# A change to a kernel

A Trainium2 kernel in raw Bass for eight cores. Each change is traced through the code before it is run; then its result is given, and at the end why.

## The inputs

From the reference program:

~~~python
D_MODEL = 1024
BATCH = 1
SEQ = 512
DEPTH = 1
CHUNK = 64
Q_BLOCK = 128
HEAD_DIM = 64
N_HEADS_FOX = D_MODEL // (2 * HEAD_DIM)
N_HEADS_DIFF = D_MODEL // (2 * HEAD_DIM)
FOX_WIDTH = N_HEADS_FOX * HEAD_DIM
DIFF_WIDTH = N_HEADS_DIFF * HEAD_DIM
MIX_WIDTH = FOX_WIDTH + DIFF_WIDTH
DIFF_HALF = HEAD_DIM // 2
IN_PROJ_WIDTH = 3 * FOX_WIDTH + N_HEADS_FOX + 3 * DIFF_WIDTH
REL_BUCKETS = 32
REL_MAX_DIST = 128
PLE_DIM = 256
PEER_HEADS = 8
PEER_N_KEYS = 128
PEER_N_EXPERTS = PEER_N_KEYS * PEER_N_KEYS
PEER_KEY_DIM = 256
PEER_TOPK = 16
PEER_TOKEN_BLOCK = 128
EPS = 1e-6
NEG_INF = -1e30
kernel_name = "fox_diffattn_peer_hybrid_layer"
_drawn_inputs = setup_inputs
def setup_inputs(seed: int = 0) -> dict:
    key = jax.random.key(seed)
    ks = jax.random.split(key, 32)
    nrm = lambda k, shape, scale: jax.random.normal(k, shape, jnp.float32) * scale
    gain = lambda k, shape: 1.0 + 0.1 * jax.random.normal(k, shape, jnp.float32)
    return {
        "x": nrm(ks[0], (BATCH, SEQ, D_MODEL), 1.0),
        "p": nrm(ks[1], (DEPTH, BATCH, SEQ, PLE_DIM), 1.0),
        "mix_norm": gain(ks[2], (DEPTH, D_MODEL)),
        "w_in": nrm(ks[3], (DEPTH, D_MODEL, IN_PROJ_WIDTH), D_MODEL ** -0.5),
        "b_f": 3.0 + 0.5 * jax.random.normal(ks[4], (DEPTH, N_HEADS_FOX), jnp.float32),
        "fox_q_gain": gain(ks[5], (DEPTH, HEAD_DIM)),
        "fox_k_gain": gain(ks[6], (DEPTH, HEAD_DIM)),
        "diff_q_gain": gain(ks[7], (DEPTH, DIFF_HALF)),
        "diff_k_gain": gain(ks[8], (DEPTH, DIFF_HALF)),
        "lambda_q1": nrm(ks[9], (DEPTH, DIFF_HALF), 0.1),
        "lambda_k1": nrm(ks[10], (DEPTH, DIFF_HALF), 0.1),
        "lambda_q2": nrm(ks[11], (DEPTH, DIFF_HALF), 0.1),
        "lambda_k2": nrm(ks[12], (DEPTH, DIFF_HALF), 0.1),
        "diff_sub_gain": gain(ks[13], (DEPTH, HEAD_DIM)),
        "rel_bias_table": nrm(ks[14], (REL_BUCKETS, N_HEADS_DIFF), 0.5),
        "w_out": nrm(ks[15], (DEPTH, MIX_WIDTH, D_MODEL), MIX_WIDTH ** -0.5),
        "peer_norm": gain(ks[16], (DEPTH, D_MODEL)),
        "peer_w_query": nrm(ks[17], (DEPTH, D_MODEL, PEER_HEADS * PEER_KEY_DIM), D_MODEL ** -0.5),
        "peer_sub_keys": nrm(ks[18], (DEPTH, PEER_HEADS, 2, PEER_N_KEYS, PEER_KEY_DIM // 2),
                             (PEER_KEY_DIM // 2) ** -0.5),
        "peer_expert_in": nrm(ks[19], (DEPTH, PEER_N_EXPERTS, D_MODEL), D_MODEL ** -0.5),
        "peer_expert_out": nrm(ks[20], (DEPTH, PEER_N_EXPERTS, D_MODEL), 0.5),
        "ple_norm": gain(ks[21], (DEPTH, D_MODEL)),
        "ple_w_gate": nrm(ks[22], (DEPTH, D_MODEL, D_MODEL), D_MODEL ** -0.5),
        "ple_w_proj": nrm(ks[23], (DEPTH, PLE_DIM, D_MODEL), PLE_DIM ** -0.5),
    }
def setup_inputs(seed=0):
    import zlib
    import numpy as np
    out = dict(_drawn_inputs(seed))
    spreads = {}
    factors = {'lambda_q2': 3.573, 'ple_norm': 3.442}
    for name, (base, spread) in spreads.items():
        noise = np.random.default_rng([zlib.crc32(name.encode()), seed]).standard_normal(out[name].shape)
        drawn = base * np.exp(spread * noise) if base else spread * noise
        out[name] = __import__('jax').numpy.asarray(drawn.astype(out[name].dtype))
    for name, factor in factors.items():
        out[name] = (out[name] * factor).astype(out[name].dtype)
    return out
~~~

## The kernel

This version passes the check below. Parts that the changes do not touch are left out, as marked.

~~~python
from contextlib import ExitStack
import numpy as np
import concourse.bass as bass
from concourse import mybir
ALU = mybir.AluOpType
ACT = mybir.ActivationFunctionType
AX_X = mybir.AxisListType.X
F32 = mybir.dt.float32
F32R = mybir.dt.float32r
U32 = mybir.dt.uint32
CORES = 8
P = 128
SEQ = 512
HALF_SEQ = SEQ // 2
D = 1024
OWN = SEQ // CORES
HALF_D = D // 2
GROUPS = 2
GROUP = OWN // GROUPS
QUARTERS = P // GROUP
QUARTER_D = D // QUARTERS
TILES = SEQ // P
OWN_TILE = TILES
CHUNKS = D // P
# ... lines 25 to 27 left out
PAIRS = HEADS // 2
FOURS = HEADS // QUARTERS
# ... lines 30 to 39 left out
STEPS = HEADS // 2
ROUNDS = HEADS // QUARTERS
# ... lines 42 to 49 stand in the diff
LAMBDA_INIT = 0.2
K_UNIT = TILES
VF_UNIT = TILES + 2 * PAIRS
UNITS = VF_UNIT + TILES
EARLY_UNITS = VF_UNIT + TILES // 2
BLOCKS = 16
K_BLOCK, VF_BLOCK = 4, 12
RAW_RING, SPLIT_RING = 3, 5
# ... lines 58 to 60 left out
GROUP_TILES = PAIRS + FOURS
S_TILES = GROUPS * GROUP_TILES
IDENT, MEAN64, SAME, IDENT2, IOTA = 0, 128, 256, 384, 448
CONST_COLS = 464
def slot(b):
    return (b - VF_BLOCK) % SPLIT_RING
def units_of_block(b):
    if b < K_BLOCK:
        return TILES - 1
    return K_UNIT + b - K_BLOCK if b < VF_BLOCK else UNITS - 1
def blocks_of_unit(u):
    if u < K_UNIT:
        return range(0, K_BLOCK)
    return [u] if u < VF_UNIT else range(VF_BLOCK, BLOCKS)
def layer(nc, x, x_tok, x_own, consts, mean_cols, own_masks, head_rows, cols, mix_row, peer_rows, lambdas, b_f,
          bucket_hot, rel_table, w_blocks, w_forget, w_q, w_out, w_query, sub_keys, experts, w_gate, w_proj, p_t, out,
          rel_rows):
    with ExitStack() as whole:
# ... lines 79 to 82 left out
        def sb(name, shape, dtype=F32):
            size = int(np.prod(shape[1:])) * 4
            t = nc.alloc_sbuf_tensor_at(name, shape, dtype, offset=at[0])
            at[0] += (size + 31) // 32 * 32
            assert at[0] <= nc.sbuf_usable_end, (name, at[0] - nc.sbuf_usable_end)
            return t
# ... lines 89 to 91 left out
            def sb(self, name, shape, dtype=F32):
                size = int(np.prod(shape[1:])) * 4
                t = nc.alloc_sbuf_tensor_at(name, shape, dtype, offset=self.at)
                self.at += (size + 31) // 32 * 32
                assert self.at <= self.end, (name, self.at - self.end)
                return t
        banks = whole.enter_context(nc.psum_tensor("banks", [P, 8, 512], F32))
# ... lines 99 to 163 left out
        k_sq = sb("k_sq", [P, SEQ])
        k_lo = nc.alloc_sbuf_tensor_at("k_lo", [P, SEQ], F32R, offset=work_at)
        k_hi = sb("k_hi", [P, SEQ], F32R)
# ... lines 167 to 195 left out
        spread = sb("spread", [P, 2, GROUP])
        n_sb = sb("n_sb", [P, QUARTER_D])
        n2T = sb("n2T", [P, GROUPS, 2, P])
        junk = sb("junk", [P, QUARTER_D])
        end = at[0]
        early = Region(att_at, k_end)
        x_sb = early.sb("x_sb", [P, TILES, D])
        early = Region(vf_at, p_at)
        tok = early.sb("tok", [P, TILES + 1, D])
        early = Region(p_at, p_end)
        x_mine = early.sb("x_mine", [P, D])
# ... lines 207 to 218 left out
        mix_gain = early.sb("mix_gain", [1, D])
# ... lines 220 to 227 left out
        late = Region(fifth_at, late_nT_at)
        w_query_of = [late.sb(f"w_query{k}", [P, CHUNKS, 2, 2 * KEY_DIM]) for k in range(2)]
        x_dup0 = late.sb("x_dup0", [P, D])
        late = Region(split_at, split_end)
        w_query_of += [late.sb(f"w_query{k}", [P, CHUNKS, 2, 2 * KEY_DIM]) for k in range(2, STEPS)]
        late = Region(late_nT_at, nT_end)
        first_ring = late.sb("first_ring", [P, FIRST_RING, 2 * D])
# ... lines 235 to 241 stand in the diff
        p_sbT = late.sb("p_sbT", [P, 2, OWN])
        x_dup1 = late.sb("x_dup1", [P, D])
        ple = late.sb("ple", [P, GROUPS, QUARTER_D])
        gate = late.sb("gate", [P, GROUPS, QUARTER_D])
        res = late.sb("res", [P, GROUPS, QUARTER_D])
# ... lines 247 to 269 left out
        k_squared, k_low, k_mean = sem("k_squared"), sem("k_low"), sem("k_mean")
# ... lines 271 to 284 left out
        gathered = [sem(f"gathered{k}") for k in range(RING)]
        last_out = sem("last_out")
        z_ready, act_ready, spread_ready, summed = (sem("z_ready"), sem("act_ready"), sem("spread_ready"),
                                                    sem("summed"))
# ... lines 289 to 291 left out
        F_BANK, Q_BANK, QT_BANK, GAIN_BANKS, REL_BANKS = 0, 1, 7, (6, 7), (2, 3)
# ... lines 293 to 301 stand in the diff
        TURNED_ORDER = (0, 2, 4, 6, 1, 3, 5, 7)
        PICKS_FROM = (0, 1, 8) + tuple(range(TOPK, PICKS, TOPK))
        SMALL_LOADS = 8
        def group_of(s):
            return s // GROUP_TILES
        def pair_of(s):
            return s % GROUP_TILES if s % GROUP_TILES < PAIRS else None
        def four_of(s):
            return s % GROUP_TILES - PAIRS
# ... lines 311 to 314 left out
        def turned_width(s):
            return P if pair_of(s) is None else OWN
        def o_cols(g, first, last):
            at_col = g * HALF_SEQ
            return slice(at_col + first * GROUP, at_col + last * GROUP)
        def w_part(lo, b):
            four, fifth = ((w_hi4, w_hi5), (w_lo4, w_lo5))[lo]
            return four[:, slot(b), :] if slot(b) < SPLIT_RING - 1 else fifth[:]
        def turned_tokens(i, q):
            return banks[:, i % 2 * 2 + q, :].rearrange("p (c t) -> p c t", t=P)
        def of_tile(part, i, q):
            return nT[:, i // 2, part, q * CHUNKS // 2:(q + 1) * CHUNKS // 2, i % 2 * P:(i % 2 + 1) * P]
        def in_halves(row):
            return row.rearrange("p (a n) -> p a n", a=2)
        def quarter(r):
# ... lines 330 to 337 stand in the diff
        with nc.Block("layer") as block:
            @block.sync
            def _(sp):
                def load_block(b):
                    if b >= RAW_RING:
                        sp.wait_ge(lo_made, b - RAW_RING + 1)
                    sp.dma_start(w_raw[:, b % RAW_RING, :], w_blocks[b]).then_inc(raw_in[b % RAW_RING], 16)
# ... lines 345 to 348 left out
                sp.dma_start(x_sb[:, 0, HALF_D:D], x[0:P, HALF_D:D]).then_inc(x_in[0], 16)
                sp.dma_start(con[:, IDENT:IDENT + P], consts[:, IDENT:IDENT + P]).then_inc(ident_in, 16)
                load_block(0)
                load_block(1)
                load_tokens(1)
                load_block(2)
                load_block(3)
# ... lines 356 to 369 left out
                load_block(K_BLOCK)
# ... lines 371 to 373 left out
                for b in range(K_BLOCK + 1, K_BLOCK + 3):
                    load_block(b)
# ... lines 376 to 379 left out
                for r in range(QUARTERS):
                    sp.dma_start(peer_row[quarter(r)], peer_rows[r].partition_broadcast(GROUP)).then_inc(late_in, 16)
                sp.dma_start(h[:].rearrange("p g n -> p (g n)"), x_own).then_inc(late_in, 16)
                sp.wait_ge(rel_moved, 16)
                sp.wait_ge(turned, 2 * TILES)
# ... lines 385 to 395 stand in the diff
                        sp.wait_ge(hot_ready, 2)
                        sp.dma_start(sk[:].rearrange("p k s c n -> p (k s c n)"), sub_keys).then_inc(sk_in, 16)
                sp.wait_ge(lo_made, BLOCKS)
# ... lines 399 to 406 left out
                sp.wait_ge(o_done, S_TILES)
# ... lines 408 to 410 left out
                for g in range(GROUPS):
                    sp.wait_ge(added, g + 1)
                    sp.dma_start(out[:, g * QUARTER_D:(g + 1) * QUARTER_D], res[:, g]).then_inc(stored, 16)
                sp.wait_ge(stored, 16 * GROUPS)
            @block.gpsimd
            def _(pool):
# ... lines 417 to 423 left out
                def low_part(b):
                    pool.wait_ge(hi_made, b + 1)
                    if b >= SPLIT_RING:
                        pool.wait_ge(proj_done, units_of_block(b - SPLIT_RING) + 1)
                    nc.gpsimd.tensor_tensor(w_part(1, b), w_raw[:, b % RAW_RING, :], w_part(0, b).bitcast(F32),
                                            ALU.subtract).then_inc(lo_made, 1)
# ... lines 430 to 434 left out
                nc.gpsimd.tensor_copy(mean_hi[:].rearrange("p m q -> p (m q)"), means).then_inc(hot_ready, 1)
# ... lines 436 to 449 stand in the diff
                            pool.wait_ge(mask_in, 32)
                        nc.gpsimd.tensor_tensor(rel_bias[:, pair], rel_bias[:, pair], d_mask[:],
                                                ALU.add).then_inc(bias_ready, 1)
                for j in range(PICKS):
                    if j in PICKS_FROM:
# ... lines 455 to 470 stand in the diff
                                                                                     axis=0)).then_inc(done, 16)
            @block.tensor
            def _(pe):
# ... lines 474 to 489 left out
                def wide_chunk(u, c):
# ... lines 491 to 506 left out
                    first, last = c == 0, c == CHUNKS - 1
# ... lines 508 to 551 left out
                def key_means(n):
                    pe.wait_ge(k_low, n + 1)
# ... lines 554 to 559 left out
                    nc.tensor.matmul(banks[:, MEAN_BANK, :], mean, k_lo[:], start=False, stop=True).then_inc(k_mean, 1)
                def tile_scores(s):
# ... lines 562 to 590 left out
                def turn_weights(s):
                    if s >= 2:
                        pe.wait_ge(pT_ready, s - 1)
                    pe.wait_ge(diag_ready, s + 1)
                    wide = turned_width(s)
                    for i in range(seen(s) // P):
                        weights_of = p_sb[:, s % P_RING, i * P:(i + 1) * P]
                        turned_to = banks[:, PT_BANKS[s % 2], i * wide:(i + 1) * wide]
                        if pair_of(s) is None:
                            t = nc.tensor.transpose(turned_to, weights_of, ident)
                        else:
                            t = nc.tensor.matmul(turned_to, weights_of, diag[:, s % 2, :], start=True, stop=True)
                    t.then_inc(pT_done, 1)
                def times_values(s):
# ... lines 605 to 647 left out
                def project_diff(g):
                    pe.wait_ge(wo_in, 16)
                    pe.wait_ge(sub_done, g + 1)
                    if g:
                        pe.wait_ge(s_max, S_TILES)
# ... lines 653 to 664 left out
                def turn_own(k):
                    if k == 1:
                        pe.wait_ge(pT_ready, S_TILES)
# ... lines 668 to 675 left out
                def query_step(k):
# ... lines 677 to 681 left out
                    else:
                        pe.wait_ge(s_max, GROUP_TILES)
# ... lines 684 to 710 left out
                def copy_tokens(g, half):
# ... lines 712 to 716 left out
                    for part in range(2):
                        r = 2 * half + part
                        if part:
                            pe.wait_ge(dup_ps, 2 * n + 1)
                        nc.tensor.matmul(banks[:, DUP_BANK, part * QUARTER_D:(part + 1) * QUARTER_D],
                                         con[quarter(r), SAME:SAME + P], n_sb[quarter(r), :], start=True,
# ... lines 723 to 726 left out
                for i, place in enumerate(((0, 3), (1, 2), (1, 5), (2, 5))):
                    after(*place, turn_tokens, i + 1)
# ... lines 729 to 732 left out
                for s in range(PAIRS):
                    after(K_UNIT + s + 2, 1, tile_scores, s)
                    after(K_UNIT + s + 2, 6, turn_weights, s)
                    after(K_UNIT + s + 3, 0, times_values, s)
                after(K_UNIT + PAIRS + 2, 5, sub_means, 0)
                for four in range(FOURS):
                    after(K_UNIT + PAIRS + 2 * four + 3, 1, tile_scores, PAIRS + four)
                    after(K_UNIT + PAIRS + 2 * four + 3, 6, turn_weights, PAIRS + four)
# ... lines 741 to 743 left out
                for u in range(EARLY_UNITS):
# ... lines 745 to 747 left out
                    for c in range(CHUNKS):
# ... lines 749 to 754 stand in the diff
                last_but_one, last = EARLY_UNITS, EARLY_UNITS + 1
                for s in range(PAIRS, GROUP_TILES):
                    times_values(s)
                more(last_but_one, range(0, 2))
# ... lines 759 to 784 stand in the diff
                project_fox(1)
                turn_own(1)
                own_mean(1)
                def embed(g):
                    pe.wait_ge(ple_in, 32)
                    pe.wait_ge(dup_out, 2 * GROUPS)
                    by_quarters(PLE_BANK, range(2), lambda c, r: w_p[:, c, columns(r)],
                                lambda c: p_sbT[:, c, g * GROUP:(g + 1) * GROUP], 0, 1, g * QUARTER_D).then_inc(ple_ps, 1)
                def gates(g, chunks):
                    pe.wait_ge(wg_in, 16)
                    pe.wait_ge(sc_out, STEPS)
                    for c in chunks:
                        pe.wait_ge(own_T, 2 * (GROUPS + g) + c % 2 + 1)
# ... lines 798 to 804 stand in the diff
                            query_step(k)
                        if j == at_pick + 1:
                            turn_query(k)
                        if j == at_pick + 2:
                            query_scores(k)
                    if j in COPY_AT:
                        copy_tokens(1, COPY_AT.index(j))
# ... lines 812 to 817 left out
                    if j in GATES_BEFORE:
                        at_chunk = 2 * (j - GATES_BEFORE[0])
                        t = gates(0, TURNED_ORDER[at_chunk:at_chunk + 2])
                        if j == GATES_BEFORE[-1]:
# ... lines 822 to 834 stand in the diff
                gates(1, TURNED_ORDER[2:]).then_inc(gate_ps, 1)
            @block.scalar
            def _(act):
                nc.scalar.preload_act_table_set("natural_log_exp_and_others")
                def high_part(b):
                    act.wait_ge(raw_in[b % RAW_RING], 16 * (b // RAW_RING) + 16)
                    if b >= SPLIT_RING:
                        act.wait_ge(proj_done, units_of_block(b - SPLIT_RING) + 1)
                    nc.scalar.copy(w_part(0, b), w_raw[:, b % RAW_RING, :]).then_inc(hi_made, 1)
                act.wait_ge(eps_ready, 1)
                def inverse_rms(i):
                    act.wait_ge(x_in[i], 16)
                    s = slice(0 if i else HALF_D, D)
# ... lines 848 to 852 left out
                    nc.scalar.activation(ln_ms[:, i:i + 1], ssq[:, i:i + 1], ACT.Ln, scale=1.0 / D,
# ... lines 854 to 866 left out
                high_part(0)
                half_high(0, 0)
                high_part(1)
                half_high(0, 1)
                inverse_rms(1)
                high_part(2)
                high_part(3)
# ... lines 874 to 879 left out
                high_part(K_BLOCK)
                act.wait_ge(small_in, 16 * SMALL_LOADS)
                act.wait_ge(filled, 1)
# ... lines 883 to 889 stand in the diff
                act.wait_ge(q_rt, 1)
# ... lines 891 to 897 left out
                def key_squares(n):
# ... lines 899 to 901 left out
                    for squares in (k_sq, k_hi):
                        nc.scalar.activation(squares[:], banks[:, PROJ_BANK + n % 2, :], ACT.Square).then_inc(k_squared, 1)
# ... lines 904 to 910 left out
                def weights(s):
                    act.wait_ge(s_shift, s + 1)
                    row = p_sb[:, s % P_RING, 0:seen(s)]
                    nc.scalar.activation(row, row, ACT.Exp, bias=shift[:, s:s + 1],
                                         accum_out=total[:, s:s + 1]).then_inc(p_ready, 1)
                o_flat = o_sq[:].rearrange("p n t -> p (n t)")
                def sub_squares(g):
                    act.wait_ge(o_done, g * GROUP_TILES + PAIRS)
# ... lines 919 to 927 left out
                    nc.scalar.activation(o_flat, o_flat, ACT.Exp, scale=-0.5).then_inc(sub_ri, 1)
# ... lines 929 to 936 stand in the diff
                        sub_squares(0)
                    if n == PAIRS + 2:
                        sub_inverse(0)
                        weights(PAIRS)
                    if n < 2 * PAIRS:
                        key_inverse(n)
                weights(PAIRS + 1)
# ... lines 944 to 947 left out
                def own_inverse(k):
                    act.wait_ge(m_ps, k + 1)
                    nc.scalar.activation(own_ln[:, k:k + 1], banks[:, MS_BANK, k:k + 1], ACT.Ln,
                                         scale=1.0 / D, bias=eps).then_inc(m_ln, 1)
# ... lines 952 to 974 left out
                def expert_softmax(k):
                    act.wait_ge(soft_in, k + 1)
                    nc.scalar.activation(g_exp[:, k, :], best[:, k % 2, :], ACT.Exp, bias=neg_best[:, k:k + 1],
                                         accum_out=g_sum[:, k:k + 1]).then_inc(soft_exp, 1)
                def activate(j):
                    act.wait_ge(z_ready, j + 1)
                    nc.scalar.activation(act_z[:, j:j + 1], z[:, j:j + 1], ACT.Gelu).then_inc(act_ready, 1)
                def tokens_out(g, half):
                    act.wait_ge(dup_ps, 4 * g + 2 * half + 2)
                    if g:
                        act.wait_ge(o_done, S_TILES)
# ... lines 986 to 988 left out
                def sigmoid(g):
                    act.wait_ge(gate_ps, g + 1)
                    nc.scalar.activation(gate[:, g], banks[:, GATE_BANKS[g], 0:QUARTER_D], ACT.Sigmoid,
# ... lines 992 to 995 left out
                query_turned_out(0)
# ... lines 997 to 1010 stand in the diff
                            query_out(k)
                        if j == at_pick + 1:
                            query_turned_out(k)
                        if j == at_pick + 2:
                            scores_out(k)
                    if j - 1 in COPY_AT:
                        tokens_out(1, COPY_AT.index(j - 1))
# ... lines 1018 to 1021 left out
                    if j == PICKS - 2:
# ... lines 1023 to 1030 stand in the diff
                nc.scalar.preload_act_table(ACT.Sigmoid)
                act.wait_ge(m_ri, GROUPS + 2)
# ... lines 1033 to 1035 left out
            def _(dve):
# ... lines 1037 to 1046 left out
                def half_low(i, q):
                    dve.wait_ge(n_hi, 2 * i + q + 1)
                    nc.vector.tensor_tensor(of_tile(1, i, q), turned_tokens(i, q), of_tile(0, i, q).bitcast(F32),
                                            ALU.subtract).then_inc(n_lo, 1)
# ... lines 1051 to 1057 left out
                def low_part(b):
                    dve.wait_ge(hi_made, b + 1)
                    nc.vector.tensor_tensor(w_part(1, b), w_raw[:, b % RAW_RING, :], w_part(0, b).bitcast(F32),
                                            ALU.subtract).then_inc(dve_lo_made, 1)
                dve.wait_ge(first_sq, 1)
                nc.vector.tensor_scalar(first_eps, first_ssq, 1.0 / D, EPS, ALU.mult, ALU.add).then_inc(first_mean, 1)
                norm_tokens(0)
                low_part(0)
                half_low(0, 0)
                low_part(1)
# ... lines 1068 to 1084 left out
                nc.vector.tensor_tensor(w_f_parts[:, :, LOW_AT:LOW_AT + HEADS], w_f[:],
                                        w_f_parts[:, :, 0:HEADS].bitcast(F32), ALU.subtract).then_inc(wf_lo, 1)
# ... lines 1087 to 1105 left out
                nc.vector.tensor_tensor(lam[:, 4:5], lam[:, 3:4], lam[:, 2:3], ALU.subtract).then_inc(lam_step, 1)
# ... lines 1107 to 1139 left out
                def forget_sums():
                    dve.wait_ge(f_step, 4)
                    dve.wait_ge(f_low, 2)
                    nc.vector.tensor_tensor(fz[:, 3, :], fz[:, 3, :], fz[:, 1, :], ALU.subtract).then_inc(f_low, 1)
# ... lines 1144 to 1147 left out
                def forget_rows():
# ... lines 1149 to 1152 left out
                    nc.vector.scalar_tensor_tensor(out=c_rows[LOW_AT:], in0=fz[:, 2, :], scalar=-1.0,
                                                   in1=c_rows[0:HEADS].bitcast(F32), op0=ALU.mult,
                                                   op1=ALU.subtract).then_inc(c_ready, 1)
# ... lines 1156 to 1172 left out
                def score_max(s):
                    pair, n_keys = pair_of(s), seen(s)
                    dve.wait_ge(s_done, s + 1)
                    if s >= P_RING:
                        dve.wait_ge(pT_done, s - P_RING + 1)
                    if pair is None:
                        dve.wait_ge(mask_in, 32)
                    elif s < PAIRS:
                        dve.wait_ge(bias_ready, PAIRS if s == P_RING - 1 else s + 1)
                    mask = f_mask[:, SEQ - n_keys:] if pair is None else rel_bias[:, pair, SEQ - n_keys:]
                    nc.vector.tensor_tensor_reduce(out=p_sb[:, s % P_RING, 0:n_keys],
                                                   in0=banks[:, s_bank(s), 0:n_keys], in1=mask,
                                                   scale=1.0, scalar=LOWEST, op0=ALU.add, op1=ALU.max,
                                                   accum_out=top[:, s:s + 1]).then_inc(s_max, 1)
                    dve.wait_ge(s_max, s + 1)
                    nc.vector.tensor_scalar(shift[:, s:s + 1], top[:, s:s + 1], -1.0, None,
                                            ALU.mult).then_inc(s_shift, 1)
                def weight_diag(s):
                    if s == 0:
                        dve.wait_ge(lam_step, 7)
                    dve.wait_ge(p_ready, s + 1)
                    nc.vector.reciprocal(inv[:, s:s + 1], total[:, s:s + 1]).then_inc(t_inv, 1)
                    dve.wait_ge(t_inv, s + 1)
                    if pair_of(s) is None:
                        row = p_sb[:, s % P_RING, 0:seen(s)]
                        nc.vector.tensor_scalar(row, row, inv[:, s:s + 1], None, ALU.mult).then_inc(diag_ready, 1)
                        return
                    if s >= 2:
                        dve.wait_ge(pT_done, s - 1)
                    nc.vector.tensor_scalar(diag[:, s % 2, :], ident2, inv[:, s:s + 1], sign, ALU.mult,
                                            ALU.mult).then_inc(diag_ready, 1)
                def weights_out(s):
                    dve.wait_ge(pT_done, s + 1)
                    if s >= 2:
                        dve.wait_ge(o_done, s - 1)
                    n = seen(s) // P * turned_width(s)
                    nc.vector.tensor_copy(pT[:, s % 2].rearrange("p i t -> p (i t)")[:, 0:n],
                                          banks[:, PT_BANKS[s % 2], 0:n]).then_inc(pT_ready, 1)
                def fox_out(g):
                    dve.wait_ge(o_done, (g + 1) * GROUP_TILES)
                    nc.vector.tensor_copy(oT[:, g, 0:PAIRS, :].rearrange("p n t -> p (n t)"),
                                          banks[:, O_BANK, o_cols(g, 0, PAIRS)]).then_inc(o_out, 1)
                def diff_out(g):
                    dve.wait_ge(sub_ri, g + 1)
                    dve.wait_ge(scaled, 3)
                    nc.vector.scalar_tensor_tensor(out=oT[:, g, PAIRS:, :].rearrange("p n t -> p (n t)"),
                                                   in0=banks[:, O_BANK, o_cols(g, PAIRS, 2 * PAIRS)],
                                                   scalar=col[:, SUB_G:SUB_G + 1],
                                                   in1=o_sq[:].rearrange("p n t -> p (n t)"), op0=ALU.mult,
                                                   op1=ALU.mult).then_inc(sub_done, 1)
                spread_queries()
                for n in range(2 * PAIRS):
# ... lines 1225 to 1228 left out
                    if n == PAIRS + 2:
                        diff_out(0)
# ... lines 1231 to 1237 left out
                    if s is not None:
                        weights_out(s)
                value_out(VF_UNIT)
                score_max(PAIRS + 1)
                weight_diag(PAIRS + 1)
                weights_out(PAIRS + 1)
# ... lines 1244 to 1250 left out
                def own_columns(k):
                    if k >= GROUPS:
                        dve.wait_ge(qy_ps, STEPS)
                    for j in range(2):
                        dve.wait_ge(own_turned, 2 * k + j + 1)
                        at_gain = OWN_G[k // GROUPS] + QUARTERS * j
                        nc.vector.tensor_tensor(
                            n2T[:, k % GROUPS, j].rearrange("p (r t) -> p r t", t=GROUP),
                            banks[:, TURN_BANKS[j], 0:P].rearrange("p (r t) -> p r t", t=GROUP),
                            col[:, at_gain:at_gain + QUARTERS].unsqueeze(2).to_broadcast([P, QUARTERS, GROUP]),
                            ALU.mult).then_inc(own_T, 1)
                def own_norm(g):
                    dve.wait_ge(m_ri, g + 1)
                    if g:
                        dve.wait_ge(dup_ps, 4)
                    nc.vector.scalar_tensor_tensor(out=n_sb[:], in0=h[:, g, :], scalar=own_rstd[:, g:g + 1],
                                                   in1=peer_row[:], op0=ALU.mult, op1=ALU.mult).then_inc(own_normed, 1)
                dve.wait_ge(late_in, 16 * (QUARTERS + 1))
# ... lines 1269 to 1275 stand in the diff
                        dve.wait_ge(top_step, steps[0])
# ... lines 1277 to 1279 left out
                    def each(op, after=(0, 0)):
                        done = []
                        for c in range(2):
# ... lines 1283 to 1285 left out
                            done.append(steps[0])
                        return done
                    def decode(first, last, side):
                        n = last - first
                        places, numbers = pos[:, first:last], pick[:, :, 0:n, 0:side]
# ... lines 1291 to 1305 left out
                        nc.vector.scalar_tensor_tensor(out=idx[:, k * TOPK + first:k * TOPK + last], in0=key[:, 0, 0:n],
                                                       scalar=float(KEYS), in1=key[:, 1, 0:n], op0=ALU.mult,
                                                       op1=ALU.add).then_inc(idx_ready, 1)
                        if k == STEPS - 1:
                            dve.wait_ge(idx_ready, STEPS + 2)
                            for part in range(2):
                                nc.vector.tensor_scalar(idx_parts[:, part:part + 1], idx[:, PICKS - 1:], 2, part,
# ... lines 1313 to 1326 left out
                    if k == 0:
# ... lines 1328 to 1334 left out
                        step(nc.vector.max(b[:, 0:8], cand2[:, 0:64]))
                        phase()
# ... lines 1337 to 1347 stand in the diff
                    if k:
# ... lines 1349 to 1357 left out
                    phase()
# ... lines 1359 to 1364 stand in the diff
                    nc.vector.reciprocal(g_inv[:, k:k + 1], g_sum[:, k:k + 1]).then_inc(g_step, 1)
                    dve.wait_ge(g_step, 2 * k + 1)
                    nc.vector.tensor_scalar(g_all[:, k * TOPK:(k + 1) * TOPK], g_exp[:, k, :], g_inv[:, k:k + 1], None,
                                            ALU.mult).then_inc(g_step, 1)
# ... lines 1369 to 1375 stand in the diff
                                                   accum_out=z[:, j:j + 1]).then_inc(z_ready, 1)
                def expert_spread(j):
                    dve.wait_ge(act_ready, j + 1)
                    dve.wait_ge(g_step, 2 * (j // TOPK) + 2)
                    if j >= 2:
# ... lines 1381 to 1398 stand in the diff
                own_columns(1)
                own_norm(1)
                def embedded(g):
                    dve.wait_ge(gated, g + 1)
                    dve.wait_ge(ple_out, 1)
# ... lines 1404 to 1419 stand in the diff
                        lift(GROUPS, Y_BANKS[0])
                    if since == TURN_GROUP:
                        own_columns(GROUPS)
                expert_spread(PICKS - 1)
                dve.wait_ge(summed, PICKS)
                lift(GROUPS + 1, Y_BANKS[1])
# ... lines 1426 to 1448 left out
        np.broadcast_to(np.arange(TOPK), (P, TOPK))], axis=1).astype(np.float32)
# ... lines 1450 to 1524 left out
~~~

## The check

Each version is built for the chip and then run in the instruction-level simulator with its race detector on. The run must end, and the outputs must be finite and agree with the reference within bounds. A version can fail by a data race, a semaphore race, a deadlock, NaN or inf, wrong values, a read of memory that it has not written, or a refusal by the build. The simulator fills memory that was never written with NaN and refuses most reads of bytes that still belong to an earlier tile.

## Change 1, to the kernel above

~~~diff
--- before.py
+++ after.py
@@ -42,8 +42,10 @@
 EARLY_GATES = 5
 PICKS = STEPS * TOPK
 GROUP_PICKS = PICKS // GROUPS
-RING = 6
-FIRST_RING = 2
+FIRST_RING, LATE_RING = 2, 4
+RING = FIRST_RING + LATE_RING
+FIRST_TWICE = 2 * FIRST_RING
+AHEAD_PICKS = FIRST_RING
 EPS = 1e-6
 NEG = -1e30
 LOWEST = -3.0e38
@@ -235,7 +237,7 @@
         late = Region(wide_at, wide_end)
         w_o = late.sb("w_o", [P, CHUNKS, D])
         late = Region(wide_at, wide_end)
-        late_ring = late.sb("late_ring", [P, RING - FIRST_RING, 2 * D])
+        late_ring = late.sb("late_ring", [P, LATE_RING, 2 * D])
         late = Region(att_at, att_end)
         w_g = late.sb("w_g", [P, CHUNKS, D])
         w_p = late.sb("w_p", [P, 2, D])
@@ -293,9 +295,11 @@
         SUB_BANKS, OUT_BANKS, MS_BANK, TURN_BANKS = (1, 6), (6, 0), 7, (2, 3)
         DUP_BANK, QY_BANK, QYT_BANK, SC_BANK = 6, 1, 6, 0
         Y_BANKS, GATE_BANKS, PLE_BANK = (5, 4), (0, 1), 6
-        QUERY_AT = {1: 3, 2: 6, 3: 10}
-        CHOOSE_AT = {7: 1, 16: 2, 24: 3}
-        COPY_AT = (14, 18)
+        QUERY_AT = {1: 4, 2: 10, 3: 14}
+        CHOOSE_FROM = {1: 7, 2: 14, 3: 20}
+        CHOOSE_PARTS = 4
+        SOFT_AT = {CHOOSE_FROM[k] + CHOOSE_PARTS - 1: k for k in CHOOSE_FROM}
+        COPY_AT = (22, 24)
         LIFT_GROUP, TURN_GROUP, MEAN_GROUP = 2, 3, 4
         EMBED_BEFORE = (PICKS - 7, PICKS - 6)
         GATES_BEFORE = range(PICKS - 5, PICKS - 1)
@@ -330,8 +334,15 @@
             return slice(r * GROUP, (r + 1) * GROUP)
         def columns(r):
             return slice(r * QUARTER_D, (r + 1) * QUARTER_D)
+        def place_of(j):
+            return j % FIRST_RING if j < FIRST_TWICE else (j - FIRST_RING) % RING
+        def uses_before(j):
+            return sum(place_of(i) == place_of(j) for i in range(j))
+        def pick_before(j):
+            earlier = [i for i in range(j) if place_of(i) == place_of(j)]
+            return earlier[-1] if earlier else None
         def gathered_rows(j, first, last):
-            place = j % RING
+            place = place_of(j)
             if place < FIRST_RING:
                 return first_ring[:, place, first:last]
             return late_ring[:, place - FIRST_RING, first:last]
@@ -385,11 +396,11 @@
                 for r in range(QUARTERS):
                     rows = bass.AP(rel_rows.tensor, r // 2 * REL_COLS, [[1, GROUP], [2 * REL_COLS, PAIRS], [1, SEQ]])
                     sp.dma_start(rel_bias[quarter(r)], rows).then_inc(rel_moved, 16)
-                load_block(K_BLOCK + 3)
+                for b in range(K_BLOCK + 3, K_BLOCK + SPLIT_RING):
+                    load_block(b)
                 sp.wait_ge(q_ps, 1)
-                load_block(K_BLOCK + 4)
                 sp.dma_start(w_o[:], w_out.rearrange("(c p) n -> p c n", p=P)).then_inc(wo_in, 16)
-                for b in range(K_BLOCK + 5, BLOCKS):
+                for b in range(K_BLOCK + SPLIT_RING, BLOCKS):
                     load_block(b)
                     if b == K_BLOCK + 6:
                         sp.wait_ge(f_done, 1)
@@ -436,14 +447,13 @@
                 low_part(K_BLOCK)
                 pool.wait_ge(small_in, 16 * SMALL_LOADS)
                 nc.gpsimd.tensor_copy(head_hot[:].rearrange("g n p -> g (n p)"), hot_raw[:]).then_inc(hot_ready, 1)
-                low_part(K_BLOCK + 1)
-                low_part(K_BLOCK + 2)
-                for n in range(2 * PAIRS + 1):
-                    if n < 2 * PAIRS:
-                        pool.wait_ge(k_squared, 2 * n + 2)
-                        nc.gpsimd.tensor_tensor(k_lo[:], k_sq[:], k_hi[:].bitcast(F32), ALU.subtract).then_inc(k_low, 1)
-                    if K_BLOCK + 3 + n < BLOCKS:
-                        low_part(K_BLOCK + 3 + n)
+                for b in range(K_BLOCK + 1, K_BLOCK + SPLIT_RING):
+                    low_part(b)
+                for n in range(2 * PAIRS):
+                    pool.wait_ge(k_squared, 2 * n + 2)
+                    nc.gpsimd.tensor_tensor(k_lo[:], k_sq[:], k_hi[:].bitcast(F32), ALU.subtract).then_inc(k_low, 1)
+                    if K_BLOCK + SPLIT_RING + n < BLOCKS:
+                        low_part(K_BLOCK + SPLIT_RING + n)
                     for pair in range(2 * n, 2 * n + 2) if n < 2 else ():
                         if pair == 0:
                             pool.wait_ge(rel_moved, 16 * (1 + QUARTERS))
@@ -455,16 +465,16 @@
                         pool.wait_ge(idx_ready, PICKS_FROM.index(j) + 1)
                     if j == 0:
                         pool.wait_ge(proj_done, UNITS)
-                    if j == FIRST_RING:
+                    if j == FIRST_TWICE:
                         pool.wait_ge(h_ps, GROUPS)
-                    if j >= RING:
-                        pool.wait_ge(summed, j - RING + 1)
+                    if pick_before(j) is not None:
+                        pool.wait_ge(summed, pick_before(j) + 1)
                     if j < PICKS - 1:
                         nc.gpsimd.indirect_dma_start(out=gathered_rows(j, 0, 2 * D), out_offset=None, in_=experts,
                                                      in_offset=bass.IndirectOffsetOnAxis(ap=idx[:, j:j + 1], axis=0)
-                                                     ).then_inc(gathered[j % RING], 16)
+                                                     ).then_inc(gathered[place_of(j)], 16)
                 pool.wait_ge(idx_ready, STEPS + 4)
-                for part, done in enumerate((gathered[(PICKS - 1) % RING], last_out)):
+                for part, done in enumerate((gathered[place_of(PICKS - 1)], last_out)):
                     nc.gpsimd.indirect_dma_start(out=gathered_rows(PICKS - 1, part * D, (part + 1) * D),
                                                  out_offset=None, in_=experts.rearrange("e (a d) -> (e a) d", a=2),
                                                  in_offset=bass.IndirectOffsetOnAxis(ap=idx_parts[:, part:part + 1],
@@ -749,6 +759,14 @@
                         wide_chunk(u, c)
                         for step, args in between.get((u, c), ()):
                             step(*args)
+                def sum_pick(j):
+                    pe.wait_ge(spread_ready, j + 1)
+                    for r in range(QUARTERS):
+                        t = nc.tensor.matmul(banks[quarter(r), Y_BANKS[j // GROUP_PICKS], 0:QUARTER_D],
+                                             spread[:, j % 2, :],
+                                             gathered_rows(j, D + r * QUARTER_D, D + (r + 1) * QUARTER_D),
+                                             start=(j % GROUP_PICKS == 0), stop=((j + 1) % GROUP_PICKS == 0))
+                    t.then_inc(summed, 1)
                 def more(u, chunks):
                     for c in chunks:
                         wide_chunk(u, c)
@@ -759,26 +777,29 @@
                 project_fox(0)
                 more(last_but_one, range(2, 5))
                 turn_own(0)
-                more(last_but_one, range(5, 6))
+                more(last_but_one, range(5, 8))
+                more(last, range(0, 2))
                 own_mean(0)
                 query_step(0)
-                more(last_but_one, range(6, 8))
+                more(last, range(2, 4))
                 turn_query(0)
-                more(last, range(0, 1))
+                more(last, range(4, 5))
                 query_scores(0)
+                more(last, range(5, 8))
+                tile_scores(GROUP_TILES)
                 copy_tokens(0, 0)
-                tile_scores(GROUP_TILES)
-                more(last, range(1, 3))
+                tile_scores(GROUP_TILES + 1)
                 copy_tokens(0, 1)
-                more(last, range(3, 8))
-                for s in range(GROUP_TILES, S_TILES + 2):
-                    if GROUP_TILES < s + 1 < S_TILES:
-                        tile_scores(s + 1)
-                    if s - 2 >= GROUP_TILES and pair_of(s - 2) is not None:
-                        times_values(s - 2)
-                    if s < S_TILES:
-                        turn_weights(s)
+                for s in range(GROUP_TILES, GROUP_TILES + PAIRS + 1):
+                    turn_weights(s)
+                    if s > GROUP_TILES:
+                        times_values(s - 1)
+                    if s + 2 < S_TILES:
+                        tile_scores(s + 2)
                 sub_means(1)
+                for j in range(AHEAD_PICKS):
+                    sum_pick(j)
+                turn_weights(S_TILES - 1)
                 for s in range(GROUP_TILES + PAIRS, S_TILES):
                     times_values(s)
                 project_diff(1)
@@ -798,7 +819,7 @@
                         t = by_quarters(GATE_BANKS[g], [c], lambda c, r: w_g[:, c, columns(r)],
                                         lambda c: own_chunk(g, c), 0, CHUNKS - 1)
                     return t
-                for j in range(PICKS):
+                for j in range(AHEAD_PICKS, PICKS):
                     since = j - GROUP_PICKS
                     for k, at_pick in QUERY_AT.items():
                         if j == at_pick:
@@ -822,13 +843,7 @@
                             t.then_inc(gate_ps, 1)
                     if j == PICKS - 1:
                         pe.wait_ge(last_out, 16)
-                    pe.wait_ge(spread_ready, j + 1)
-                    for r in range(QUARTERS):
-                        t = nc.tensor.matmul(banks[quarter(r), Y_BANKS[j // GROUP_PICKS], 0:QUARTER_D],
-                                             spread[:, j % 2, :],
-                                             gathered_rows(j, D + r * QUARTER_D, D + (r + 1) * QUARTER_D),
-                                             start=(j % GROUP_PICKS == 0), stop=((j + 1) % GROUP_PICKS == 0))
-                    t.then_inc(summed, 1)
+                    sum_pick(j)
                 turn_own(GROUPS + 1)
                 gates(1, TURNED_ORDER[:2])
                 own_mean(GROUPS + 1)
@@ -883,7 +898,7 @@
                 nc.scalar.copy(w_f_parts[:, :, 0:HEADS], w_f[:]).then_inc(wf_hi, 1)
                 act.wait_ge(lam_step, 4)
                 nc.scalar.activation(lam[:, 2:4], lam[:, 0:2], ACT.Exp).then_inc(lam_exp, 1)
-                for b in range(K_BLOCK + 1, K_BLOCK + 3):
+                for b in range(K_BLOCK + 1, K_BLOCK + SPLIT_RING):
                     high_part(b)
                 act.wait_ge(q_step, 3)
                 nc.scalar.activation(q_ms[:, 2, :], q_ms[:, 1, :], ACT.Ln, bias=eps).then_inc(q_rt, 1)
@@ -929,8 +944,8 @@
                 for n in range(2 * PAIRS + 1):
                     if n < 2 * PAIRS:
                         key_squares(n)
-                    if K_BLOCK + 3 + n < BLOCKS:
-                        high_part(K_BLOCK + 3 + n)
+                    if K_BLOCK + SPLIT_RING + n < BLOCKS:
+                        high_part(K_BLOCK + SPLIT_RING + n)
                     if 1 <= n <= PAIRS:
                         weights(n - 1)
                     if n == PAIRS + 1:
@@ -997,14 +1012,17 @@
                 scores_out(0)
                 tokens_out(0, 0)
                 tokens_out(0, 1)
-                expert_softmax(0)
-                for s in range(GROUP_TILES, S_TILES):
+                for s in range(GROUP_TILES, S_TILES - 1):
                     weights(s)
                 sub_squares(1)
                 sub_inverse(1)
+                weights(S_TILES - 1)
+                expert_softmax(0)
+                for j in range(AHEAD_PICKS):
+                    activate(j)
                 own_squares(1)
                 own_inverse(1)
-                for j in range(PICKS):
+                for j in range(AHEAD_PICKS, PICKS):
                     since = j - GROUP_PICKS
                     for k, at_pick in QUERY_AT.items():
                         if j == at_pick:
@@ -1023,8 +1041,8 @@
                         act.wait_ge(ple_ps, GROUPS)
                         nc.scalar.copy(ple[:].rearrange("p g n -> p (g n)"), banks[:, PLE_BANK, :]).then_inc(ple_out, 1)
                     activate(j)
-                    if j in CHOOSE_AT:
-                        expert_softmax(CHOOSE_AT[j])
+                    if j in SOFT_AT:
+                        expert_softmax(SOFT_AT[j])
                 nc.scalar.preload_act_table_set("natural_log_exp_and_others")
                 own_squares(GROUPS + 1)
                 own_inverse(GROUPS + 1)
@@ -1269,7 +1287,6 @@
                 dve.wait_ge(h_ps, 1)
                 lift(0, OUT_BANKS[0])
                 own_columns(0)
-                own_norm(0)
                 steps = [0]
                 def choose(k):
                     def phase():
@@ -1337,11 +1354,16 @@
                         step(nc.vector.max_index(pos[:, 0:8], b[:, 0:8], cand2[:, 0:64]))
                         phase()
                         decode(1, 8, 8)
+                        yield
                         dve.wait_ge(sc_out, 1)
+                    if k:
+                        yield
                     others = each(lambda c: nc.vector.match_replace(work[:, c, :], v16[:, c, 0:8], scores[:, k % 2, c, :],
                                                                     LOWEST), best8)
                     next8 = each(lambda c: nc.vector.max(v16[:, c, 8:16], work[:, c, :]), others)
                     each(lambda c: nc.vector.max_index(i16[:, c, 8:16], v16[:, c, 8:16], work[:, c, :]), next8)
+                    if k:
+                        yield
                     step(sums(TOPK, cand[:]))
                     phase()
                     flat = cand[:].rearrange("p a b -> p (a b)")
@@ -1359,6 +1381,8 @@
                     step(nc.vector.max_index(pos[:, 8:16], b[:, 8:16], cand2[:]))
                     phase()
                     dve.sem_inc(soft_in, 1)
+                    if k:
+                        yield
                     decode(0 if k else 8, TOPK, TOPK)
                 def expert_weights(k):
                     dve.wait_ge(soft_exp, k + 1)
@@ -1369,7 +1393,7 @@
                 def expert_dot(j):
                     if j % GROUP_PICKS == 0:
                         dve.wait_ge(dup_out, 2 * (j // GROUP_PICKS) + 2)
-                    dve.wait_ge(gathered[j % RING], 16 * (j // RING) + 16)
+                    dve.wait_ge(gathered[place_of(j)], 16 * uses_before(j) + 16)
                     rows_in = gathered_rows(j, 0, D)
                     nc.vector.tensor_tensor_reduce(out=rows_in, in0=x_dup[j // GROUP_PICKS][:], in1=rows_in, scale=1.0,
                                                    scalar=0.0, op0=ALU.mult, op1=ALU.add,
@@ -1381,18 +1405,30 @@
                         dve.wait_ge(summed, j - 1)
                     nc.vector.tensor_scalar(spread[:, j % 2, :], ident4, act_z[:, j:j + 1], g_all[:, j:j + 1], ALU.mult,
                                             ALU.mult).then_inc(spread_ready, 1)
-                choose(0)
-                expert_weights(0)
+                first_choice = choose(0)
+                next(first_choice)
+                own_norm(0)
                 value_out(VF_UNIT + 2)
                 value_out(VF_UNIT + 3)
-                for s in range(GROUP_TILES, S_TILES + 2):
-                    if s < S_TILES:
-                        score_max(s)
-                    if GROUP_TILES <= s - 1 < S_TILES:
-                        weight_diag(s - 1)
-                    if GROUP_TILES <= s - 2:
-                        weights_out(s - 2)
-                diff_out(1)
+                score_max(GROUP_TILES)
+                score_max(GROUP_TILES + 1)
+                for s in range(GROUP_TILES, S_TILES):
+                    weight_diag(s)
+                    if s > GROUP_TILES:
+                        weights_out(s - 1)
+                    if s + 2 < S_TILES:
+                        score_max(s + 2)
+                    if s == GROUP_TILES + 1:
+                        for _ in first_choice:
+                            pass
+                    if s == GROUP_TILES + PAIRS:
+                        diff_out(1)
+                        expert_weights(0)
+                        for j in range(AHEAD_PICKS):
+                            expert_dot(j)
+                weights_out(S_TILES - 1)
+                for j in range(AHEAD_PICKS):
+                    expert_spread(j)
                 fox_out(1)
                 dve.wait_ge(h_ps, 2)
                 lift(1, OUT_BANKS[1])
@@ -1404,16 +1440,20 @@
                     nc.vector.tensor_tensor(gate[:, g], gate[:, g], ple[:, g], ALU.mult).then_inc(lifted, 1)
                     dve.wait_ge(lifted, g + 1)
                     nc.vector.tensor_tensor(res[:, g], gate[:, g], h[:, g], ALU.add).then_inc(added, 1)
-                for j in range(PICKS):
+                choices = {}
+                for j in range(AHEAD_PICKS, PICKS):
                     if j == PICKS - 1:
                         expert_spread(j - 1)
                     expert_dot(j)
-                    if 0 < j < PICKS - 1:
+                    if AHEAD_PICKS < j < PICKS - 1:
                         expert_spread(j - 1)
-                    if j in CHOOSE_AT:
-                        choose(CHOOSE_AT[j])
-                    if j - 2 in CHOOSE_AT:
-                        expert_weights(CHOOSE_AT[j - 2])
+                    for k, at_pick in CHOOSE_FROM.items():
+                        if j == at_pick:
+                            choices[k] = choose(k)
+                        if at_pick <= j < at_pick + CHOOSE_PARTS:
+                            next(choices[k], None)
+                        if j == at_pick + CHOOSE_PARTS + 1:
+                            expert_weights(k)
                     since = j - GROUP_PICKS
                     if since == LIFT_GROUP:
                         dve.wait_ge(summed, GROUP_PICKS)
~~~

### Trace

Step 1. Hunks in order.
- Constants: `FIRST_RING, LATE_RING = 2, 4`, so RING stays 6. FIRST_TWICE = 4 and AHEAD_PICKS = 2 are new. `late_ring` keeps its shape.
- Schedules: QUERY_AT and COPY_AT move. CHOOSE_FROM, CHOOSE_PARTS and SOFT_AT replace CHOOSE_AT.
- `place_of`, `uses_before` and `pick_before` replace `j % RING`, `j // RING` and `j - RING` in `gathered_rows`, the `gathered` semaphores and the waits on `summed`.
- Sync: block loads are regrouped; block 8 is now loaded before `q_ps`.
- Pool: low parts up to block 8 come before the key loop, and the gather waits change.
- PE: `sum_pick` is new. The order around query step 0, the group 1 attention tiles, two early picks and `turn_weights(11)` is rewritten.
- ACT: high parts are regrouped; `weights(11)`, `expert_softmax(0)` and `activate(0..1)` are reordered.
- DVE: `choose` becomes a generator. Attention of group 1 is interleaved with choice 0 and with picks 0 and 1.

Step 2. Ring indices. Places for j = 0..9 are 0, 1, 0, 1, 2, 3, 4, 5, 0, 1. Pick 2 waits `summed` 1, pick 8 (previous user 2) waits 3, and pick 10 (previous user 4) waits 5. `uses_before` is 1 for pick 2 and 2 for pick 8, giving waits of 32 and 48 on `gathered[0]`. Pick 63 has place 61 % 6 = 1, with earlier users 1, 3, 9, ..., 57, which is 11 uses and a wait of 192. The first half of the last gather increments `gathered[1]`, which matches. Each reuse follows the `summed` of the previous user, so one gather per semaphore is in flight. The first late place is pick 4, behind `pool.wait_ge(h_ps, GROUPS)` at FIRST_TWICE. The ring closes.

Step 3. Block splitting. Blocks 5 to 8 are loaded, split high on ACT and split low on Pool. `load_block(8)` waits `lo_made` 6, and block 5 is the sixth low part overall. ACT `high_part(8)` waits raw block 8 and proj_done `units_of_block(3) + 1` = 4. Pool follows in the same order, and nothing there needs `q_ps`. No cycle is visible, though the left-out waits near ACT's loop are not seen.

Step 4. Query step 0. Does `own_norm(0)`, now behind the first part of `choose(0)`, starve anything? PE issues `query_scores(0)` and `tile_scores(6)` before `copy_tokens(0, 0)`. The scores that the first choice part reads therefore do not depend on `own_norm(0)`. ACT's `tokens_out(0, ...)` needs `dup_ps` 2 and 4, which arrive after `own_norm(0)`. The waits inside `tile_scores` and `copy_tokens` are left out; the printed lines show no cycle.

Step 5. Group 1 attention, first trips. GROUP_TILES = 6 and S_TILES = 12.
- PE: scores 6 and 7; then s = 6: turn 6, scores 8; s = 7: turn 7, values 6, scores 9.
- DVE: max 6, max 7; s = 6: diag 6, max 8; s = 7: diag 7, `weights_out(6)`, max 9, rest of choice 0.

Turn 6 needs `diag_ready` 7, and DVE supplies it before it needs scores 8. `weights_out(6)` waits `pT_done` 7, given by turn 6. It also waits `o_done` 5, which group 0 gave. Values 6 follow. This part advances.

Step 6. Middle and end of the PE loop. The range is 6..10, so its last trip is s = 10: turn 10, values 9, and no more scores because 12 is not below 12. Scores 11 were issued at s = 9. After the loop, `pT_done` is 11 and `o_done` is 10. `sub_means(1)` follows ACT's `sub_squares(1)`, which waits for `o_done` 10. That is satisfied.

Step 7. DVE at s = 10: diag 10, `weights_out(9)` (`pT_done` 10 is met), then `diff_out(1)` on `sub_ri` 2. After that comes `expert_weights(0)` on `soft_exp` 1. ACT order is weights 10, sub squares, sub inverse, weights 11, softmax 0. Weights 11 needs `s_shift` 12, and max 11 ran on DVE at s = 9. `soft_in` was incremented at s = 7. Dots 0 and 1 need `gathered[0]` and `gathered[1]`, which Pool issues once `idx_ready` 1 and 2 and `proj_done` UNITS hold. All are reachable. At s = 11 come diag 11 (`p_ready` 12 is met) and `weights_out(10)`, met by turn 10.

Step 8. What follows on each side? On DVE:
`weights_out(S_TILES - 1)`
`for j in range(AHEAD_PICKS): expert_spread(j)`
The first starts with `dve.wait_ge(pT_done, s + 1)`, that is 12. On PE:
`for j in range(AHEAD_PICKS): sum_pick(j)`
`turn_weights(S_TILES - 1)`
`sum_pick(0)` starts with `pe.wait_ge(spread_ready, j + 1)`, that is 1.

Could another instruction raise either? `spread_ready` is incremented only in `expert_spread`, whose first call is behind `weights_out(11)`. `pT_done` is incremented only by `t.then_inc(pT_done, 1)` in `turn_weights`, once per tile. Six tiles of group 0 plus 6..10 give 11, and the twelfth stands behind `sum_pick(0)` and `sum_pick(1)`. PE waits on DVE and DVE waits on PE.

Step 9. Could queue behaviour break the cycle? The Trainium skill's PSUM page says the VectorE queue is strict FIFO, and that on TensorE only weight loads may move ahead of in-flight matmuls, while matmuls start and complete in program order. Here the waits stand in each engine's own instruction stream, so the transposes of tile 11 cannot pass the blocked wait. The DVE spread cannot pass its wait either. The other engines do not help: ACT finishes `activate(1)`, then stops at group 1's own work. Pool stops at pick 2 on `summed` 1.

Step 10. Remaining places. `sum_pick(0)` writes bank 5 while tile 11 is unfinished. Several bank assignments are left out, and the instruction is never reached. `diff_out(1)` reads the O bank before values 10 and 11 are issued, because PE sits at `spread_ready`; no collision arises. The generator parts for k > 0 have four pieces (three yields and a tail), matching CHOOSE_PARTS = 4; `decode` finishes at picks 10, 17 and 23, before gathers 16, 32 and 48 are needed by dots. SBUF shapes do not grow.

Step 11. Weighing. The cycle between `spread_ready` 1 and `pT_done` 12 does not depend on timing and stands ahead of every later pick. A race in the unseen waits would be only possible, whereas this stop is certain. The forecast is that the run will hang with PE at `sum_pick(0)` and DVE at `weights_out(11)`.

Verdict before the run: it deadlocks (chance of passing: 2 in 100).

### Result

The version deadlocked.

~~~text
DeadlockException: Deadlock detected!
simulate(): machine quiescent with 46 timeline(s) still parked — deadlock:
  core 0 I-1559: parked on SemWait { wait: SyncWait { sync_type: semaphore, id: 219, ant_name: Some("spread_ready"), wait_mode: sem_ge_imm, wait_value: Some(1), wait_reg: None }, receive_overhead_ns: 29 }
  core 0 I-227: parked on SemWait { wait: SyncWait { sync_type: semaphore, id: 181, ant_name: Some("o_done"), wait_mode: sem_ge_imm, wait_value: Some(12), wait_reg: None }, receive_overhead_ns: 0 }
  core 0 I-2516: parked on SemWait { wait: SyncWait { sync_type: semaphore, id: 189, ant_name: Some("h_ready"), wait_mode: sem_ge_imm, wait_value: Some(4), wait_reg: None }, receive_overhead_ns: 8 }
[cut]
~~~

## Trying a fix

Step 8 found it: the parked wait on `spread_ready` for 1 is `sum_pick(0)` on PE, ahead of the turn that raises `pT_done` to 12. Turning tile 11 first needs only `diag_ready` 12 and `pT_ready` 10, and both early picks stay ahead of the last values.

~~~diff
--- before.py
+++ after.py
@@ -798,7 +798,7 @@
                         tile_scores(s + 2)
                 sub_means(1)
+                turn_weights(S_TILES - 1)
                 for j in range(AHEAD_PICKS):
                     sum_pick(j)
-                turn_weights(S_TILES - 1)
                 for s in range(GROUP_TILES + PAIRS, S_TILES):
                     times_values(s)
~~~

With tile 11 turned first, `weights_out(11)` sees `pT_done` 12, its `o_done` 10 already holds, and both spreads follow to release `sum_pick(0)` and `sum_pick(1)`. No count or allocation changes. Bank 5 is now first written by the picks after all turned weights have been copied out. The risk left is a race in the rearranged query and score order, whose bank waits are left out, or a late pick that the hang hid. Chance of passing: 77 in 100.

The patched version passed the check.

The run confirms that turning tile 11 ahead of the two early picks ends the wait; it does not show the original pick order to be sound for bank 5, and the patched version was not run on a chip. The patch cures the fault. It gives up only the place of the two sums ahead of that turn; they still precede `times_values(10)`. No printed line shows another place to mend.

## Why change 1 failed

Each engine takes the waits in its own stream in order, so an increment that stands behind a wait cannot serve it. This follows from the code. Before the change every pick's sum and every `expert_spread` came after all of group 1's attention on both engines, so no turn stood behind a pick.

A chip would hang too (not run): the Trainium skill's debugging page names unsatisfiable semaphore waits as a cause of hangs.

The trace in hindsight. The forecast was right. Step 8 decided it, by pairing the two quoted waits and counting the turns. Step 6's `o_done` of 10 agrees with the parked wait for 12. Step 3's reading that block 5 brings `lo_made` to 6 rests on left-out lines, since the printed DVE `low_part` increments `dve_lo_made` instead. Step 4 leaves the waits inside `tile_scores` and `copy_tokens` unseen, and step 10 the bank assignments. The patched version keeps the lines of steps 3 and 4, so for the simulator it settles those doubts. Of step 10's doubt about bank 5 it settles a part: the picks may write that bank before values 10 and 11, but a write before tile 11 is turned stays untested. It also settles the ring indices of step 2.

To carry over. When work is inserted between an engine's existing steps, find the increment it waits for. Then check that nothing ahead of that increment on its engine waits, directly or through another engine, for a step now placed behind the inserted work.
